# A change to a kernel

A Trainium2 kernel in Tile. Each change is traced through the code before it is run; then its result is given, and at the end why.

## The reference

~~~python
import jax, jax.numpy as jnp
from jax import lax
import numpy as np
D_MODEL = 2048
BATCH = 1
SEQ = 256
DEPTH = 1
CHUNK = 64
HEAD_DIM = 128
MIX_WIDTH = D_MODEL
N_HEADS_FOX = MIX_WIDTH // (2 * HEAD_DIM)
N_HEADS_SB = MIX_WIDTH // (2 * HEAD_DIM)
WIDTH_FOX = N_HEADS_FOX * HEAD_DIM
WIDTH_SB = N_HEADS_SB * HEAD_DIM
IN_COLS = 3 * WIDTH_FOX + N_HEADS_FOX + 3 * WIDTH_SB
D_FF = ((8 * D_MODEL // 3 + 255) // 256) * 256
CONV_WIDTH = 3
Q_BLOCK = 128
EPS = 1e-6
kernel_name = "fox_stickbreak_hybrid_convffn"
def rms_norm(x, g):
    x32 = x.astype(jnp.float32)
    y = x32 * lax.rsqrt(jnp.mean(x32 * x32, axis=-1, keepdims=True) + EPS)
    return (y * g.astype(jnp.float32)).astype(x.dtype)
def to_heads(t, n_heads):
    b, s, _ = t.shape
    return t.reshape(b, s, n_heads, HEAD_DIM).transpose(0, 2, 1, 3)
def from_heads(t):
    b, h, s, d = t.shape
    return t.transpose(0, 2, 1, 3).reshape(b, s, h * d)
def to_blocks(t):
    b, h, s = t.shape[:3]
    nb = s // Q_BLOCK
    t = t.reshape((b, h, nb, Q_BLOCK) + t.shape[3:])
    return jnp.moveaxis(t, 2, 0)
def from_blocks(t):
    nb, b, h, qb, d = t.shape
    return jnp.moveaxis(t, 0, 2).reshape(b, h, nb * qb, d)
def forgetting_attention(q, k, v, c):
    s_len = k.shape[2]
    scale = HEAD_DIM ** -0.5
    k_pos = jnp.arange(s_len)
    k32 = k.astype(jnp.float32)
    c32 = c.astype(jnp.float32)
    def block(args):
        qi, ci, bi = args
        logits = jnp.einsum('bhqd,bhkd->bhqk', qi.astype(jnp.float32), k32) * scale
        logits = logits + ci[..., None] - c32[:, :, None, :]
        q_pos = bi * Q_BLOCK + jnp.arange(Q_BLOCK)
        mask = k_pos[None, :] <= q_pos[:, None]
        logits = jnp.where(mask, logits, -jnp.inf)
        p = jax.nn.softmax(logits, axis=-1)
        return jnp.einsum('bhqk,bhkd->bhqd', p.astype(v.dtype), v)
    nb = s_len // Q_BLOCK
    out = lax.map(block, (to_blocks(q), to_blocks(c32), jnp.arange(nb)))
    return from_blocks(out)
def stick_breaking_attention(q, k, v):
    s_len = k.shape[2]
    scale = HEAD_DIM ** -0.5
    k_pos = jnp.arange(s_len)
    k32 = k.astype(jnp.float32)
    def block(args):
        qi, bi = args
        z = jnp.einsum('bhqd,bhkd->bhqk', qi.astype(jnp.float32), k32) * scale
        q_pos = bi * Q_BLOCK + jnp.arange(Q_BLOCK)
        mask = k_pos[None, :] < q_pos[:, None]
        log_beta = jax.nn.log_sigmoid(z)
        log_one_minus = jnp.where(mask, log_beta - z, 0.0)
        key_axis = log_one_minus.ndim - 1
        suffix = lax.cumsum(log_one_minus, axis=key_axis, reverse=True) - log_one_minus
        weights = jnp.where(mask, jnp.exp(log_beta + suffix), 0.0)
        return jnp.einsum('bhqk,bhkd->bhqd', weights.astype(v.dtype), v)
    nb = s_len // Q_BLOCK
    out = lax.map(block, (to_blocks(q), jnp.arange(nb)))
    return from_blocks(out)
def hybrid_mixer(h, w_in_l, b_forget_l, q_norm_l, k_norm_l, out_norm_fox_l, out_norm_sb_l, w_out_l):
    proj = h @ w_in_l
    splits = [WIDTH_FOX, 2 * WIDTH_FOX, 3 * WIDTH_FOX, 3 * WIDTH_FOX + N_HEADS_FOX,
              3 * WIDTH_FOX + N_HEADS_FOX + WIDTH_SB, 3 * WIDTH_FOX + N_HEADS_FOX + 2 * WIDTH_SB]
    qa, ka, va, fa, qb, kb, vb = jnp.split(proj, splits, axis=-1)
    qa = rms_norm(to_heads(qa, N_HEADS_FOX), q_norm_l)
    ka = rms_norm(to_heads(ka, N_HEADS_FOX), k_norm_l)
    log_f = jax.nn.log_sigmoid((fa + b_forget_l).astype(jnp.float32))
    c = jnp.cumsum(log_f, axis=1).transpose(0, 2, 1)
    out_a = forgetting_attention(qa, ka, to_heads(va, N_HEADS_FOX), c)
    out_b = stick_breaking_attention(to_heads(qb, N_HEADS_SB), to_heads(kb, N_HEADS_SB),
                                     to_heads(vb, N_HEADS_SB))
    merged = jnp.concatenate([rms_norm(from_heads(out_a), out_norm_fox_l),
                              rms_norm(from_heads(out_b), out_norm_sb_l)], axis=-1)
    return merged @ w_out_l
def conv_ffn(h, w_up_l, conv_w_l, conv_b_l, w_down_l):
    u = h @ w_up_l
    c = u.shape[-1]
    u = lax.conv_general_dilated(
        u, conv_w_l[:, None, :].astype(u.dtype), window_strides=(1,),
        padding=[(CONV_WIDTH - 1, 0)], dimension_numbers=('NWC', 'WIO', 'NWC'),
        feature_group_count=c) + conv_b_l
    gate, val = jnp.split(u, 2, axis=-1)
    return (jax.nn.silu(gate) * val) @ w_down_l
def setup_inputs(seed: int = 0) -> dict:
    key = jax.random.key(seed)
    ks = jax.random.split(key, 14)
    nrm = jax.random.normal
    f32 = jnp.float32
    return {
        "x": nrm(ks[0], (BATCH, SEQ, D_MODEL), f32),
        "attn_norm": 1.0 + 0.02 * nrm(ks[1], (DEPTH, D_MODEL), f32),
        "w_in": nrm(ks[2], (DEPTH, D_MODEL, IN_COLS), f32) * D_MODEL ** -0.5,
        "b_forget": 3.0 + 0.5 * nrm(ks[3], (DEPTH, N_HEADS_FOX), f32),
        "q_norm": 1.0 + 0.02 * nrm(ks[4], (DEPTH, HEAD_DIM), f32),
        "k_norm": 1.0 + 0.02 * nrm(ks[5], (DEPTH, HEAD_DIM), f32),
        "out_norm_fox": 1.0 + 0.02 * nrm(ks[6], (DEPTH, WIDTH_FOX), f32),
        "out_norm_sb": 1.0 + 0.02 * nrm(ks[7], (DEPTH, WIDTH_SB), f32),
        "w_out": nrm(ks[8], (DEPTH, MIX_WIDTH, D_MODEL), f32) * MIX_WIDTH ** -0.5,
        "ffn_norm": 1.0 + 0.02 * nrm(ks[9], (DEPTH, D_MODEL), f32),
        "w_up": nrm(ks[10], (DEPTH, D_MODEL, 2 * D_FF), f32) * D_MODEL ** -0.5,
        "conv_w": nrm(ks[11], (DEPTH, CONV_WIDTH, 2 * D_FF), f32) * CONV_WIDTH ** -0.5,
        "conv_b": 0.02 * nrm(ks[12], (DEPTH, 2 * D_FF), f32),
        "w_down": nrm(ks[13], (DEPTH, D_FF, D_MODEL), f32) * D_FF ** -0.5,
    }
def reference(x, attn_norm, w_in, b_forget, q_norm, k_norm, out_norm_fox, out_norm_sb,
              w_out, ffn_norm, w_up, conv_w, conv_b, w_down):
    for layer in range(DEPTH):
        h = rms_norm(x, attn_norm[layer])
        x = x + hybrid_mixer(h, w_in[layer], b_forget[layer], q_norm[layer], k_norm[layer],
                             out_norm_fox[layer], out_norm_sb[layer], w_out[layer])
        h = rms_norm(x, ffn_norm[layer])
        x = x + conv_ffn(h, w_up[layer], conv_w[layer], conv_b[layer], w_down[layer])
    return x
_drawn_inputs = setup_inputs
def setup_inputs(seed=0):
    import zlib
    import numpy as np
    out = dict(_drawn_inputs(seed))
    spreads = {}
    factors = {'q_norm': 6.291,
     'k_norm': 5.396,
     'out_norm_fox': 5.074,
     'out_norm_sb': 5.313,
     'ffn_norm': 4.844,
     'conv_b': 5.169}
    for name, (base, spread) in spreads.items():
        noise = np.random.default_rng([zlib.crc32(name.encode()), seed]).standard_normal(out[name].shape)
        drawn = base * np.exp(spread * noise) if base else spread * noise
        out[name] = __import__('jax').numpy.asarray(drawn.astype(out[name].dtype))
    for name, factor in factors.items():
        out[name] = (out[name] * factor).astype(out[name].dtype)
    return out
~~~

## The kernel

This version passes the check below. Parts that the changes do not touch are left out, as marked.

~~~python
from collections import deque
from contextlib import ExitStack, nullcontext
import concourse.bass as bass
import concourse.tile as tile
from concourse import mybir
from concourse._compat import with_exitstack
F32 = mybir.dt.float32
F32R = mybir.dt.float32r
AF = mybir.ActivationFunctionType
ALU = mybir.AluOpType
AX = mybir.AxisListType
P = 128
D = 2048
S = 256
NT = S // P
KT = D // P
HD = 128
NH = 8
WF = NH * HD
IN_COLS = 6 * WF + NH
DFF = 5632
NFT = DFF // P
EPS = 1e-6
BIG = -1.0e30
QSCALE = HD ** -0.5
C_ID, C_TRI, C_ONE = (P * i for i in range(3))
C_MF = 3 * P
C_MS, C_NTRI, C_NONE = (C_MF + P * i for i in range(1, 4))
C_COLS = C_MF + 4 * P
AHEAD = 200
WINDOW = 2
FFN_PARTS = [(max(f, 0), f + 8) for f in range(-4, NFT - 4, 8)]
# ... lines 33 to 52 left out
):
# ... lines 54 to 58 left out
    const = ctx.enter_context(tc.tile_pool(name="const", bufs=1))
    big = ctx.enter_context(tc.tile_pool(name="big", bufs=1))
    small = ctx.enter_context(tc.tile_pool(name="small", bufs=4))
    psa = ctx.enter_context(tc.tile_pool(name="psa", bufs=2, space=bass.MemoryType.PSUM))
    psb = ctx.enter_context(tc.tile_pool(name="psb", bufs=2, space=bass.MemoryType.PSUM))
    def f32(t):
        return t.bitcast(F32)
    NC2 = 2 * NFT
    cs = const.tile([P, C_MF], F32, name="cs")
    prow = const.tile([50, P], F32, name="prow")
    bf = const.tile([P, NH], F32, name="bf")
    x2 = big.tile([P, NT, D], F32, name="x2", tag="x2")
    xt = [x2[:, t, :] for t in range(NT)]
    xp = xf.rearrange("(t p) d -> p t d", p=P)
    def load_x(k, n):
        nc.sync.dma_start(x2[:, :, k * P : (k + n) * P], xp[:, :, k * P : (k + n) * P])
# ... lines 75 to 77 left out
    def load_parameters(masks):
        r0 = KT
        for src, n in (
            (ffn_norm, KT), (out_norm_fox, NH), (out_norm_sb, NH), (q_norm, 1), (k_norm, 1)
        ):
            nc.sync.dma_start(prow[r0 : r0 + n, :], src[0].rearrange("(n p) -> n p", p=P))
            r0 += n
        nc.sync.dma_start(cs[:, P:], cst[:, P:C_MF])
        nc.sync.dma_start(masks, cst[:, C_MF:])
        nc.sync.dma_start(bf, b_forget.to_broadcast([P, NH]))
    def rsqrt(out_, ss, scale, n):
        a = small.tile([P, n], F32, name="rs_a", tag=f"rs_a{n}")
        y = small.tile([P, n], F32, name="rs_y", tag=f"rs_y{n}")
        u = small.tile([P, n], F32, name="rs_u", tag=f"rs_u{n}")
        dve.tensor_scalar(a, ss, scale, EPS, op0=ALU.mult, op1=ALU.add)
        act.activation(y, a, AF.Ln)
        act.activation(y, y, AF.Exp, scale=-0.5)
        dve.tensor_tensor(u, a, y, op=ALU.mult)
        dve.tensor_tensor(u, u, y, op=ALU.mult)
        dve.tensor_scalar(u, u, -0.5, 1.5, op0=ALU.mult, op1=ALU.add)
        dve.tensor_tensor(out_, y, u, op=ALU.mult)
    pcol = const.tile([P, 50], F32, name="pcol")
    ga = const.tile([P, KT], F32, name="ga")
# ... lines 101 to 103 left out
    def columns(dst, rows, n):
        pp = psb.tile([P, 512], F32, name="pp", tag="t")
        nc.tensor.transpose(pp[:, :n], rows, ident[:n, :n])
        dve.tensor_copy(dst, pp[:, :n])
    hT = big.tile([P, KT, 2, S], F32R, name="hT")
    def transposed_split(k, g, n=2):
        ps = psb.tile([P, 2, S], F32, name="ps_x", tag="t")
# ... lines 111 to 124 left out
    def sums_of_squares(ss, c, tiles=range(NT)):
        for t in tiles:
            junk = late.tile([P, 512], F32, name="junk", tag="raw", bufs=4)
            act.activation(junk, xt[t][:, c * 512 : (c + 1) * 512], AF.Square, accum_out=ss[:, t, c : c + 1])
    def token_factors(ss, n, diagonal=True):
        rstd = const.tile([P, NT], F32, name=f"rstd{n}")
        ssum = small.tile([P, NT], F32, name="ssum", tag="ssum")
        dve.tensor_reduce(ssum, ss, axis=AX.X, op=ALU.add)
        rsqrt(rstd, ssum, 1.0 / D, NT)
        dg = []
        for t in range(NT if diagonal else 0):
            dg.append(small.tile([P, P], F32, name="dg", tag="dg", bufs=2))
            dve.tensor_scalar(dg[t], ident, rstd[:, t : t + 1], None, op0=ALU.mult)
        return rstd, dg
    def in_every_partition(dg, n, pool):
        R = pool.tile([P, S], F32, name=f"R{n}")
        pr = psb.tile([P, S], F32, name="pr", tag="t")
        for t in range(NT):
            nc.tensor.matmul(pr[:, t * P : (t + 1) * P], ones, dg[t], start=t == 0, stop=t == NT - 1)
        dve.tensor_copy(R, pr)
        return R
    waiting = deque()
    def step():
        for g in list(waiting)[:WINDOW]:
            if next(g, g) is g:
                waiting.remove(g)
    def finish():
        while waiting:
            step()
    def load(src):
        raw = wraw.tile([P, 2048], F32, name="w_raw", tag="w_raw")
        a, b = src.shape[1:]
        nc.sync.dma_start(raw[:, : a * b].rearrange("p (a b) -> p a b", a=a), src)
        return raw
    def split(raw, a, b):
        hi = whi.tile([P, 2048], F32R, name="w_hi", tag="w_hi")
        lo = wlo.tile([P, 2048], F32R, name="w_lo", tag="w_lo")
        n = a * b
        act.copy(hi[:, :n], raw[:, :n])
        dve.tensor_tensor(lo[:, :n], raw[:, :n], f32(hi[:, :n]), op=ALU.subtract)
        return (
            hi[:, :n].rearrange("p (a b) -> p a b", a=a),
            lo[:, :n].rearrange("p (a b) -> p a b", a=a),
        )
    def weights(src, a, b):
        with tc.high_priority(offset=AHEAD):
            return split(load(src), a, b)
    def rows_of(w, k0, n, c0, cols):
        return w[k0 * P : (k0 + n) * P, c0 : c0 + cols].rearrange("(k p) c -> p k c", p=P)
    def in_three(accs, parts, n, lhs, starts, stops, more=False):
        hi, lo = parts
        order = [(i, l, hi) for i in range(n) for l in range(2)] + [(i, 0, lo) for i in range(n)]
        for j, (i, l, r) in enumerate(order):
            for t, o in enumerate(accs):
                nc.tensor.matmul(
                    o, lhs(i, l, t), r[:, i, :], start=starts and j == 0,
                    stop=stops and j == 3 * n - 1, skip_group_check=more,
                )
    def of_half(h, part, t):
        return h[:, part, t * P : (t + 1) * P]
    def token_major(lhs, w, k0, nk, c0, cols):
        acc = psa.tile([P, NT, 512], F32, name="acc", tag="acc")
        for k in range(0, nk, 4):
            parts = weights(rows_of(w, k0 + k, 4, c0, cols), 4, cols)
            in_three(
                [acc[:, t, :cols] for t in range(NT)], parts, 4,
                lambda i, part, t: of_half(lhs(k + i), part, t), k == 0, k + 4 == nk,
            )
            step()
        return acc
    def from_features(acc, parts, kh, n=8):
# ... lines 196 to 211 left out
    def feature_major(w, c0, pool, tag):
        acc = pool.tile([P, 2, 512], F32, name="pu", tag=tag)
        for kh in range(2):
            from_features(acc, weights(rows_of(w, 8 * kh, 8, c0, 2 * P), 8, 2 * P), kh)
            step()
        return acc
    def summed(pool, acc, tag, **kw):
        t2 = pool.tile([P, 2, S], F32, name="t2", tag=tag, **kw)
        with tc.high_priority(offset=2 * AHEAD):
            act.copy(t2, acc[:, :, S:])
            dve.tensor_tensor(t2, acc[:, :, :S], t2, op=ALU.add)
        return t2
    with ExitStack() as actx:
        at = actx.enter_context(tc.tile_pool(name="at", bufs=1))
        pss = actx.enter_context(tc.tile_pool(name="pss", bufs=2, space=bass.MemoryType.PSUM))
        tmp = actx.enter_context(tc.tile_pool(name="tmp", bufs=2))
        wraw = actx.enter_context(tc.tile_pool(name="wraw", bufs=3))
        whi = actx.enter_context(tc.tile_pool(name="whi", bufs=2))
        wlo = actx.enter_context(tc.tile_pool(name="wlo", bufs=2))
        late = actx.enter_context(tc.tile_pool(name="late", bufs=1))
        def project(c0, cols):
            return token_major(lambda k: hT[:, k], wi, 0, KT, c0, cols)
        def scaled(dst, ps, t):
            act.activation(dst, ps, AF.Identity, scale=rstd1[:, t : t + 1])
        def to_heads(dst, rows, t, scale):
            ps = psb.tile([P, 4, P], F32, name="ps_h", tag="t")
            for h in range(4):
                nc.tensor.transpose(ps[:, h, :], rows[:, h * HD : (h + 1) * HD], ident)
            full, hi, lo = dst[t]
            for o in (full, hi):
                if o is not None:
                    act.activation(o, ps, AF.Identity, scale=scale)
            if lo is not None:
                dve.scalar_tensor_tensor(lo, ps, scale, f32(hi), op0=ALU.mult, op1=ALU.subtract)
        def fox_rows(acc, dst, g, steps=2):
            rows = []
            for t in range(NT):
                raw = late.tile([P, 512], F32, name="raw", tag="raw", bufs=4)
                scaled(raw, acc[:, t, :], t)
                rows.append(raw)
            for t in range(NT):
                raw = rows[t]
                r3 = raw.rearrange("p (h d) -> p h d", h=4)
                sq = late.tile([P, 512], F32, name="sq", tag="raw", bufs=4)
                dve.tensor_tensor(sq, raw, raw, op=ALU.mult)
                ss = small.tile([P, 4], F32, name="ss", tag="ss")
                dve.tensor_reduce(ss, sq.rearrange("p (h d) -> p h d", h=4), axis=AX.X, op=ALU.add)
                r = small.tile([P, 4], F32, name="r", tag="r")
                rsqrt(r, ss, 1.0 / HD, 4)
# ... lines 261 to 266 left out
        oT = [late.tile([P, 2, S], F32R, name=f"oT{h}") for h in range(NH)]
        vA_low = late.tile([P, WF], F32R, name="vA_low", tag="two_heads")
        done = []
        ssq = [late.tile([P, S], F32, name=f"ssq{i}") for i in range(2)]
        def attended(po, h, g, group):
            if len(done) == NH:
                two = late.tile([P, 2, 2, S], F32R, name="oT89", tag="two_heads")
                oT.extend([two[:, 0], two[:, 1]])
                oT.extend(late.tile([P, 2, S], F32R, name=f"oT{i}") for i in range(NH + 2, 2 * NH - 4))
# ... lines 276 to 280 left out
            dve.scalar_tensor_tensor(
                o[:, 1, :], po, g[:, h : h + 1], f32(o[:, 0, :]), op0=ALU.mult, op1=ALU.subtract
            )
            if h == 0:
                act.activation(ssq[group], po, AF.Square)
            else:
                sq = tmp.tile([P, S], F32, name="osq", tag="t1", bufs=3)
                act.activation(sq, po, AF.Square)
                dve.tensor_tensor(ssq[group], ssq[group], sq, op=ALU.add)
        zeros = at.tile([P, S], mybir.dt.bfloat16, name="zeros")
        dve.memset(zeros, 0.0)
# ... lines 292 to 296 left out
        idle = pss.tile([P, S], F32, name="idle", tag="s")
        def keep_busy(n):
            for _ in range(n):
                nc.tensor.matmul(idle, zeros[:, :P], zeros, start=True, stop=True)
        ss1 = const.tile([P, NT, 4], F32, name="ss1")
        def opening():
            acc = psa.tile([P, NT, 512], F32, name="acc", tag="acc")
            pairs = [[(0, 1), (1, 1)]] + [[(0, 2)]] * 7
            raws, parts = [], []
            def load_w(c, which=None, queue=nc.sync):
                if c == len(raws):
                    raw = wraw.tile([P, 2048], F32, name="w_raw", tag="w_raw")
                    raws.extend([raw[:, :1024], raw[:, 1024:]])
                for i, n in [(which, 1)] if which is not None else [(0, 2)]:
                    queue.dma_start(
                        raws[c][:, i * 512 : (i + n) * 512].rearrange("p (a b) -> p a b", a=n),
                        rows_of(wi, 2 * c + i, n, 0, 512),
                    )
            def split_w(c):
                hi = whi.tile([P, 2048], F32R, name="w_hi", tag="w_hi")
                lo = wlo.tile([P, 2048], F32R, name="w_lo", tag="w_lo")
                parts.append([t[:, :1024].rearrange("p (a b) -> p a b", a=2) for t in (hi, lo)])
                for i, n in pairs[c]:
                    cols = slice(i * 512, (i + n) * 512)
                    if c == i == 0:
                        dve.tensor_copy(hi[:, cols], raws[c][:, cols])
                        for k in range(2):
                            transposed_split(k, ga, 1)
                    else:
                        act.copy(hi[:, cols], raws[c][:, cols])
                    dve.tensor_tensor(
                        lo[:, cols], raws[c][:, cols], f32(hi[:, cols]), op=ALU.subtract
                    )
            def multiply(c, i, n, high):
                hi, lo = (p[:, i : i + n] for p in parts[c])
                order = [(j, l, hi) for j in range(n) for l in range(2)] if high else [(j, 0, lo) for j in range(n)]
                for m, (j, l, r) in enumerate(order):
                    for t in range(NT):
                        nc.tensor.matmul(
                            acc[:, t, :], of_half(hT[:, 2 * c + i + j], l, t), r[:, j, :],
                            start=high and c == i == m == 0, stop=not high and c == 7 and m == n - 1,
                        )
            load_x(0, 2)
# ... lines 340 to 357 left out
            def behind(c):
                transposed_split(2 * c + 2, ga)
                split_w(c + 1)
            multiply(0, 0, 1, True)
            multiply(0, 1, 1, True)
            behind(0)
            sums_of_squares(ss1, 0, [0])
            multiply(0, 0, 1, False)
            multiply(0, 1, 1, False)
            for c in range(1, 8):
                if c < 7:
                    behind(c)
                sums_of_squares(ss1, c // 2, [c % 2])
                if c == 2:
                    load_w(6)
                    load_w(7)
                multiply(c, 0, 2, True)
                multiply(c, 0, 2, False)
            return acc
        with tc.high_priority(offset=AHEAD), tc.manual_schedule(
# ... lines 378 to 380 left out
        masks = late.tile([P, 4 * P], F32, name="masks", tag="raw", bufs=4)
        load_parameters(masks)
        rstd1, _ = token_factors(ss1, 1, diagonal=False)
        columns(pcol, prow, 50)
        masksR = at.tile([P, 4 * P], F32R, name="masksR")
# ... lines 386 to 391 left out
        gq = const.tile([P, 1], F32, name="gq")
        dve.tensor_scalar(gq, g_q, QSCALE, None, op0=ALU.mult)
        low = big.tile([P, 2, 16 * P], F32R, name="low", tag="x2")
        scored = []
        def of_four(t):
            return t.rearrange("p (h s) -> p h s", h=4)
        def full_tile(name):
            return at.tile([P, 4, P], F32, name=name, tag="full", bufs=4)
        def high_tile(name):
            return at.tile([P, 4, S], F32R, name=name, tag="high", bufs=2)
        def fox_queries(half):
            hi, lo = (of_four(low[:, half, 4 * P * i : 4 * P * (i + 1)]) for i in range(2))
            return (full_tile(f"qA{half}"), None, None), (None, hi, lo)
        def fox_keys(half):
            hi, lo = high_tile(f"kA{half}"), of_four(low[:, half, 8 * P :])
            return (full_tile(f"kA{half}_0"), hi[:, :, :P], lo[:, :, :P]), (None, hi[:, :, P:], lo[:, :, P:]), (hi, lo)
        def of_parts(o, a, b, start, stop):
            for i, (j, k) in enumerate(((0, 0), (0, 1), (1, 0))):
                nc.tensor.matmul(o, a[j], b[k], start=start and i == 0, stop=stop and i == 2)
        qT0 = fox_queries(0)
        waiting.append(fox_rows(acc_q0, qT0, gq, 4))
        step()
        vA = (at.tile([P, WF], F32R, name="vA"), vA_low, at.tile([P, WF], F32, name="vA_t1"))
        def values(dst, acc):
            hi, lo, rest = dst
            scaled(hi, acc[:, 0, :], 0)
            scaled(rest, acc[:, 1, :], 1)
            dve.scalar_tensor_tensor(
                lo, acc[:, 0, :], rstd1[:, 0:1], f32(hi), op0=ALU.mult, op1=ALU.subtract
            )
        lf = at.tile([P, NT, NH], F32, name="lf")
        for j in range(3):
            acc = project(2 * WF + 344 * j, 344)
            n = 344 if j < 2 else 336
            for t in range(NT):
                if j == 2:
                    dve.scalar_tensor_tensor(
                        lf[:, t, :], acc[:, t, 336:344], rstd1[:, t : t + 1], bf,
                        op0=ALU.mult, op1=ALU.add,
                    )
            values([v[:, 344 * j : 344 * j + n] for v in vA], acc[:, :, :n])
        c_of = at.tile([P, NT, NH], F32, name="c_of")
        minus_c = [at.tile([P, 4, S], F32, name=f"minus_c{i}", tag=f"minus_c{i}") for i in range(2)]
        dram = actx.enter_context(tc.tile_pool(name="dram", bufs=1, space=bass.MemoryType.DRAM))
        c_rows = dram.tile([NH, S], F32, name="c_rows")
        def gates():
            la = tmp.tile([P, NT, NH], F32, name="la", tag="la")
            act.activation(la, lf, AF.Abs)
            act.activation(la, la, AF.Exp, scale=-1.0)
            act.activation(la, la, AF.Ln, bias=1.0)
            dve.scalar_tensor_tensor(lf, lf, 0.0, la, op0=ALU.min, op1=ALU.subtract)
            yield
            pc = psb.tile([P, NT, NH], F32, name="pc", tag="t")
            nc.tensor.matmul(pc[:, 0, :], tri, lf[:, 0, :], start=True, stop=False)
            nc.tensor.matmul(pc[:, 1, :], ones, lf[:, 0, :], start=False, stop=False)
            nc.tensor.matmul(pc[:, 1, :], tri, lf[:, 1, :], start=False, stop=True)
            dve.tensor_copy(c_of, pc)
            yield
            pr = psb.tile([P, S], F32, name="pcr", tag="t")
            for t in range(NT):
                nc.tensor.transpose(pr[:NH, t * P : (t + 1) * P], c_of[:, t, :], ident)
            mine = tmp.tile([P, S], F32, name="mine", tag="t1", bufs=3)
# ... lines 454 to 460 left out
        def weighted(v, hs, w):
            wp, w1 = w
            po = psb.tile([P, S], F32, name="ps_o", tag="t")
            for i, (j, k) in enumerate(((0, 0), (0, 1), (1, 0))):
                nc.tensor.matmul(po, v[j][:, hs], wp[:, k], start=i == 0, stop=False)
            nc.tensor.matmul(po[:, P:], v[2][:, hs], w1, start=False, stop=True)
            return po
        def weights_tiles(name):
            return (
                tmp.tile([P, 2, S], F32R, name=name, tag="pT"),
                tmp.tile([P, P], F32, name=f"{name}1", tag="pT1"),
            )
        def fox_head(h, qT, kT, first):
# ... lines 474 to 476 left out
            ps = pss.tile([P, 3, P], F32, name="ps_s", tag="s")
            s0, s1 = ps[:, 0, :], ps[:, 1:3, :].rearrange("p a b -> p (a b)")
            j = h % 4
            nc.tensor.matmul(s0, qT[0][0][:, j, :], kT[0][0][:, j, :], start=True, stop=False)
            of_parts(s1, [t[:, j, :] for t in qT[1][1:]], [t[:, j, :] for t in kT[2]], False, True)
            scored.append(h)
            pr = tmp.tile([P, 3, P], F32, name="pr", tag="pr")
            p0, p1 = pr[:, 0, :], pr[:, 1:3, :].rearrange("p a b -> p (a b)")
            for o, s, t in ((p0, s0, 0), (p1, s1, 1)):
                dve.scalar_tensor_tensor(
                    o, minus_c[h // 4][:, h % 4, : (t + 1) * P], c_of[:, t, h : h + 1], s, op0=ALU.add, op1=ALU.add
                )
            diagonal = pr[:, 0::2, :]
            dve.tensor_tensor(diagonal, diagonal, mask2, op=ALU.add)
            nm = small.tile([P, NT], F32, name="nm", tag="nm")
            dve.tensor_reduce(nm[:, 0:1], p0, axis=AX.X, op=ALU.max, negate=True)
            dve.tensor_reduce(nm[:, 1:2], p1, axis=AX.X, op=ALU.max, negate=True)
            l = small.tile([P, NT], F32, name="l", tag="l")
            act.activation(p0, p0, AF.Exp, bias=nm[:, 0:1], accum_out=l[:, 0:1])
            act.activation(p1, p1, AF.Exp, bias=nm[:, 1:2], accum_out=l[:, 1:2])
            rl = small.tile([P, NT], F32, name="rl", tag="rl")
            dve.reciprocal(rl, l)
            dve.tensor_scalar(p0, p0, rl[:, 0:1], None, op0=ALU.mult)
            dve.tensor_scalar(p1, p1, rl[:, 1:2], None, op0=ALU.mult)
            yield
            yield
            pt = pss.tile([P, 3, P], F32, name="ps_p", tag="s")
# ... lines 504 to 508 left out
            act.copy(pT1, pt[:, 2, :])
            dve.tensor_tensor(pT[:, 1], pt0, f32(pT[:, 0]), op=ALU.subtract)
            yield
            attended(weighted(vA, slice(h * HD, (h + 1) * HD), (pT, pT1)), h, g_fox, 0)
        for half in range(2):
            if half:
                qT = fox_queries(1)
                waiting.append(fox_rows(project(512, 512), qT, gq))
                step()
            else:
                qT = qT0
            kT = fox_keys(half)
# ... lines 521 to 526 left out
        R1 = at.tile([P, S], F32, name="R1")
        row1 = dram.tile([NT, P], F32, name="row1")
        for t in range(NT):
            nc.gpsimd.dma_start(row1[t : t + 1, :].rearrange("t p -> p t"), rstd1[:, t : t + 1])
        nc.gpsimd.dma_start(R1, row1.rearrange("t p -> (t p)").unsqueeze(0).to_broadcast([P, S]))
        def sb_heads(c0, scale, parts):
            heads = []
            for i in range(0, 4, 2):
                acc = feature_major(wi, c0 + i * P, psa, "acc")
                t2 = summed(tmp, acc, "t2", bufs=1)
                dve.scalar_tensor_tensor(
# ... lines 538 to 542 left out
                act.copy(full, t2[:, :, P:])
                dve.tensor_tensor(lo, some, f32(hi), op=ALU.subtract)
                heads.extend((full[:, j, :], hi[:, j, :], lo[:, j, :]) for j in range(2))
            return heads
        def last_rows(name, n):
            return [late.tile([P, 4 * P], F32R, name=name, tag="raw", bufs=4) for _ in range(n)]
        def sb_queries(half):
            places = []
            def parts(i):
                if not places:
                    assert scored[:4] == [0, 1, 2, 3]
                    lows = last_rows("q1_low", 2) if half else [low[:, 0, 4 * P * j : 4 * P * (j + 1)] for j in range(2)]
                    places.extend((full_tile(f"qB{half}_1"), high_tile(f"qB{half}"), lows))
                full, hi, lows = places
                return full[:, i : i + 2, :], hi[:, i : i + 2, :], lows[i // 2].rearrange("p (h s) -> p h s", h=2)
            return sb_heads(B0 + 512 * half, QSCALE, parts)
        def sb_keys(half):
            places = []
            def parts(i):
                if not places:
                    two = last_rows("k1_parts", 2) if half else [low[:, 0, 4 * P * j : 4 * P * (j + 1)] for j in (2, 3)]
                    places.extend((full_tile(f"kB{half}_1"), *(of_four(t) for t in two)))
                return tuple(o[:, i : i + 2, :] for o in places)
            return sb_heads(B0 + WF + 512 * half, 1.0, parts)
        def sb_head(h, qT, kT, v):
            (q1, *q), (k1, *k) = qT[h % 4], kT[h % 4]
            ps = pss.tile([P, 3, P], F32, name="ps_z", tag="s")
            z0, z1 = ps[:, 0:2, :].rearrange("p a b -> p (a b)"), ps[:, 2, :]
            zz = ps.rearrange("p a b -> p (a b)")
            mm = nc.tensor.matmul
            of_parts(z0, k, q, True, False)
            mm(z1, k1, q1, start=False, stop=True)
            scored.append(NH + h)
            e = tmp.tile([P, 3 * P], F32, name="e", tag="pr")
# ... lines 577 to 579 left out
            sp = tmp.tile([P, 3, P], F32, name="sp", tag="sp", bufs=1)
            diagonal = sp[:, 0::2, :]
            sp = sp.rearrange("p a b -> p (a b)")
            dve.scalar_tensor_tensor(sp, zz, 0.0, e, op0=ALU.max, op1=ALU.add)
            dve.tensor_tensor(diagonal, diagonal, limit2, op=ALU.min)
            sps = tmp.tile([P, 2, 3 * P], F32R, name="sps", tag="sps")
            act.copy(sps[:, 0, :], sp)
            dve.tensor_tensor(sps[:, 1, :], sp, f32(sps[:, 0, :]), op=ALU.subtract)
            yield
            for i in range(2):
                s = sps[:, i, :]
                mm(zz, ntri[:, :P], s, start=False, stop=False, skip_group_check=True)
                mm(ps[:, 1, :], ntri[:, P:], s[:, 2 * P :], start=False, stop=i == 1, skip_group_check=True)
            e = tmp.tile([P, 3, P], F32, name="e", tag="pr")
            act.activation(e, ps, AF.Exp)
# ... lines 595 to 598 left out
            dve.tensor_tensor(w1, e[:, 2, :], limit, op=ALU.min)
            dve.tensor_tensor(w[:, 1], e0, f32(w[:, 0]), op=ALU.subtract)
            yield
            attended(weighted(v, slice((h % 4) * HD, (h % 4 + 1) * HD), (w, w1)), h, g_sb, 1)
        for half in range(2):
# ... lines 604 to 607 left out
            v = [
                at.tile([P, 512], dt, name=f"{name}{half}", tag=tag, bufs=1)
# ... lines 610 to 614 left out
        ss2 = const.tile([P, NT, 4], F32, name="ss2")
        def next_rows(c):
            for k in range(4 * c, 4 * c + 4, 2):
                transposed_split(k, g_ffn)
            yield
        for group in range(2):
            rg = const.tile([P, NT], F32, name=f"rg{group}")
            if group == 1:
                finish()
            for c in range(4):
                acc = token_major(lambda k: oT[group * NH + k], wo, group * NH, NH, 512 * c, 512)
                if group == c == 0:
                    assert scored[: NH + 4] == list(range(NH + 4))
                    x2 = big.tile([P, NT, D], F32, name="x2", tag="x2")
# ... lines 629 to 631 left out
                if c == 0:
                    pg = psb.tile([P, NT], F32, name="pg", tag="t")
# ... lines 634 to 639 left out
                for t in range(NT):
                    xs = xt[t][:, c * 512 : (c + 1) * 512]
                    dve.scalar_tensor_tensor(
                        xs, acc[:, t, :], rg[:, t : t + 1], xs, op0=ALU.mult, op1=ALU.add
                    )
                if group == 1:
# ... lines 646 to 648 left out
    ccol = const.tile([P, 4, NC2], F32, name="ccol")
    wlo = ctx.enter_context(tc.tile_pool(name="wlo2", bufs=3))
    whi = ctx.enter_context(tc.tile_pool(name="whi2", bufs=3))
    wraw = ctx.enter_context(tc.tile_pool(name="wraw2", bufs=4))
    wsum = ctx.enter_context(tc.tile_pool(name="wsum", bufs=1))
    ff = ctx.enter_context(tc.tile_pool(name="ff", bufs=2))
    fu = ctx.enter_context(tc.tile_pool(name="fu", bufs=1))
    psf = ctx.enter_context(tc.tile_pool(name="psf", bufs=2, space=bass.MemoryType.PSUM))
    crow = ff.tile([NC2, 4, P], F32, name="crow", tag="val", bufs=1)
    nc.sync.dma_start(crow[:, :3, :], conv_w[0].rearrange("w (n p) -> n w p", p=P))
    nc.sync.dma_start(crow[:, 3, :], conv_b[0].rearrange("(n p) -> n p", p=P))
    up = [fu.tile([P, 2, 2 + S], F32, name=f"up{i}") for i in range(2)]
# ... lines 661 to 663 left out
    def parameters():
        pc = psb.tile([P, 4, NC2], F32, name="pcc", tag="t")
        for i in range(4):
            nc.tensor.transpose(pc[:, i, :], crow[:, i, :], ident[:NC2, :NC2])
        dve.tensor_copy(ccol, pc)
    steps = []
    def new_step(load, sums, prepare, matmuls, follow=None):
        steps.append((load, sums, prepare, matmuls, follow))
    class Part:
        def __init__(self, f_lo, f_hi):
            self.f_lo, self.f_hi = f_lo, f_hi
            self.pairs, self.gates, self.sums = [], [], []
    def convolved(ps, f0, tag, bufs):
        u = up[f0 // 2 % 2 ^ (f0 >= NFT)]
        yield
        t2 = ff.tile([P, 2, S], F32, name="t2", tag="t2")
        act.copy(t2, ps[:, :, S:])
        dve.tensor_tensor(t2, ps[:, :, :S], t2, op=ALU.add)
        R = tokens[0].unsqueeze(1).to_broadcast([P, 2, S])
        dve.tensor_tensor(u[:, :, 2:], t2, R, op=ALU.mult)
        yield
        yield
        a = ff.tile([P, 2, S], F32, name=tag, tag=tag, bufs=bufs)
        taps = [ff.tile([P, 2, S], F32, name="tap", tag="t2") for _ in range(2)]
# ... lines 688 to 700 left out
        for tap in taps:
            dve.tensor_tensor(a, a, tap, op=ALU.add)
        return a
    def gate_follows(part, ps, f0):
        a = yield from convolved(ps, f0, "gate", 4)
        yield
        act.activation(a, a, AF.Silu)
        part.gates.append(a)
    T5, S2, S4, T7 = (0, 1), (1, 1), (1, 0), (0, 0)
    def val_follows(part, ps, f0):
        a = yield from convolved(ps, NFT + f0, "val", 1)
        gate = part.gates[(f0 - part.f_lo) // 2]
        dve.tensor_tensor(gate, gate, a, op=ALU.mult)
        yield
        g2 = ff.tile([P, 2, 2, S], F32R, name="g2", tag="g2", bufs=7)
        act.copy(g2[:, 0], gate)
        yield
        dve.tensor_tensor(g2[:, 1], gate, f32(g2[:, 0]), op=ALU.subtract)
        part.pairs.append(g2)
        if part.f_hi == NFT:
            return
        half = (part.f_hi - part.f_lo) // 4
        n = len(part.pairs) - 1 - half
        if n >= 0:
            g1, g2 = part.gates[n], part.gates[n + half]
            a11, a21 = g1[:, :, :P], g1[:, :, P:]
            a12, a22 = g2[:, :, :P], g2[:, :, P:]
            dve.tensor_tensor(a11, a11, a21, op=ALU.subtract)
            dve.tensor_tensor(a21, a21, a22, op=ALU.subtract)
            dve.scalar_tensor_tensor(a22, a11, -1.0, a22, op0=ALU.mult, op1=ALU.subtract)
            dve.tensor_tensor(a12, a12, a22, op=ALU.add)
        if n == half - 1:
            both = [(part.gates[n], part.gates[n + half]) for n in range(half)]
            yield
            for gs in both:
                s = ff.tile([P, 2, 2, 2, S], F32R, name="s", tag="s")
                for i, g in enumerate(gs):
                    act.copy(s[:, 0, i], g)
                part.sums.append(s)
            yield
            for s, gs in zip(part.sums, both):
                for i, g in enumerate(gs):
                    dve.tensor_tensor(s[:, 1, i], g, f32(s[:, 0, i]), op=ALU.subtract)
    def up_pieces(part, f0, follows):
        c0 = f0 * P + (DFF if follows is val_follows else 0)
        cell = []
        def piece(kh):
            mem = {}
            def loads():
                mem["raw"] = load(rows_of(wu, 8 * kh, 8, c0, 2 * P))
            def prepare():
                mem["parts"] = split(mem["raw"], 8, 2 * P)
            def matmuls():
                if kh == 0:
                    cell.append(psa.tile([P, 2, 512], F32, name="pu", tag="acc"))
                from_features(cell[0], mem["parts"], kh, 8 if c0 else 4)
            new_step(loads, None, prepare, matmuls, (lambda: follows(part, cell[0], f0)) if kh else None)
        piece(0)
        yield
        piece(1)
        yield
    def added(c, ps, t, op=ALU.add, final=False, n=512):
        xs = xt[t][:, c : c + n]
        dve.tensor_tensor(xs, xs, ps, op=op)
        if final:
            nc.sync.dma_start(of[t * P : (t + 1) * P, c : c + n], xs)
        yield
    def down_in_seven(part, c0):
        nk = (part.f_hi - part.f_lo) // 2
        w11, w12, w21, w22 = (
            rows_of(wd, part.f_lo + nk * h, nk, c0 + i * 512, 512) for h in range(2) for i in range(2)
        )
        mem = {}
        def of_pairs(h, t):
            return lambda i, p, _: part.pairs[(nk * h + i) // 2][:, p, i % 2, t * P : (t + 1) * P]
        def of_sums(q):
            n, t = q
            return lambda i, p, _: part.sums[i // 2][:, p, n, i % 2, t * P : (t + 1) * P]
        def plus(into, src):
            nc.gpsimd.dma_start(
                mem[into][:, : nk * 512].rearrange("p (a b) -> p a b", a=nk), src, accum_op=ALU.add
            )
        def product(bank, new, lhs, weights, to, op=ALU.add, load_=None, sums=None, then=None):
            t, h = to
            def loads():
                for name, src in load_ or ():
                    mem[name] = load(src)
            def prepare():
                mem["parts", bank, to] = split(mem[weights], nk, 512)
                if then:
                    then()
            def matmuls():
                if new:
                    pool, tag = (psf, "a") if bank == "bank_a" else (psb, "t")
                    mem[bank] = pool.tile([P, 512], F32, name=bank, tag=tag)
                in_three([mem[bank]], mem["parts", bank, to], nk, lhs(), new, True, more=not new)
            new_step(
                loads, sums, prepare, matmuls,
                lambda: added(c0 + 512 * h, mem[bank], t, op),
            )
        def sum_of(a, b, into, then=None):
            def sums():
                if into not in mem:
                    mem[into] = wsum.tile([P, 2048], F32, name="w_sum", tag="w_sum")
                w, x, y = (mem[m][:, : nk * 512] for m in (into, a, b))
                dve.tensor_tensor(w, x, y, op=ALU.add)
                if then:
                    then()
            return sums
        product("bank_a", True, lambda: of_pairs(0, 0), "11", (0, 0), load_=[("11", w11)])
        yield
        product("bank_c", True, lambda: of_pairs(1, 0), "21", (0, 0), load_=[("21", w21)])
        yield
        product("bank_b", True, lambda: of_sums(T5), "w", (1, 1), load_=[("12", w12)], sums=sum_of("11", "12", "w", lambda: plus("12", w22)))
        yield
        product("bank_a", False, lambda: of_sums(S2), "w", (0, 1), ALU.subtract, [("22", w22)], sum_of("w", "22", "w"), lambda: plus("w", w21))
        yield
        product("bank_a", False, lambda: of_sums(T7), "12", (1, 1), ALU.subtract)
        yield
        product("bank_b", False, lambda: of_sums(S4), "22", (0, 1))
        yield
        product("bank_a", False, lambda: of_pairs(1, 1), "w", (1, 0))
        yield
    def down_plain(part, c):
        n = (part.f_hi - part.f_lo) // 4
        ends = c == D - 512
        sizes = [(0, 0, 512), (1, 0, 256), (1, 256, 256)] if ends else [(t, 0, 512) for t in range(NT)]
        cells = []
        def piece(kh):
            mem = {}
            def loads():
                mem["raw"] = load(rows_of(wd, part.f_lo + 4 * kh, 4, c, 512))
            def prepare():
                mem["parts"] = split(mem["raw"], 4, 512)
            def product(some):
                hi, lo = mem["parts"]
                order = [(i, l, hi) for i in range(4) for l in range(2)] + [(i, 0, lo) for i in range(4)]
                for j, (i, l, r) in enumerate(order):
                    g = part.pairs[2 * kh + i // 2][:, :, i % 2]
                    for (t, c0, cols), o in some:
                        nc.tensor.matmul(
                            o, of_half(g, l, t), r[:, i, c0 : c0 + cols],
                            start=kh == 0 and j == 0, stop=kh == n - 1 and j == 11,
                        )
            def matmuls():
                if kh == 0 and ends:
                    for i, (_, _, cols) in enumerate(sizes):
                        pool, tag = (psf, "a") if i < 2 else (psb, "t")
                        cells.append(pool.tile([P, 512], F32, name="bank_a", tag=tag)[:, :cols])
                elif kh == 0:
                    acc = psa.tile([P, NT, 512], F32, name="acc", tag="acc")
                    cells.extend(acc[:, t, :] for t in range(NT))
                both = list(zip(sizes, cells))
                for some in [[b] for b in both] if ends and kh == n - 1 else [both]:
                    product(some)
            def follow():
                for (t, c0, cols), o in zip(sizes, cells):
                    yield from added(c + c0, o, t, final=True, n=cols)
            new_step(loads, None, prepare, matmuls, follow if kh == n - 1 else None)
        for kh in range(n):
            piece(kh)
            yield
    last = None
    for f_lo, f_hi in FFN_PARTS:
        part = Part(f_lo, f_hi)
        pieces = [
            p for f in range(f_lo, f_hi, 2) for follows in (gate_follows, val_follows)
            for p in [up_pieces(part, f, follows)] * 2
        ]
        behind = deque(g for c in (0, 1024) for g in [down_in_seven(last, c)] * 7 if last)
        for i, piece in enumerate(pieces):
            next(piece)
            if i >= 16 - 14 and behind:
                next(behind.popleft())
        last = part
    for c in (0, 1024):
        halves = [down_plain(last, c + i * 512) for i in range(2)]
        for g in halves + halves:
            next(g)
    ctx.enter_context(
        tc.manual_schedule(
            engines={mybir.EngineType.PE, mybir.EngineType.DVE, mybir.EngineType.Activation, mybir.EngineType.SP}
        )
    )
    LOAD, SUM, SPLIT = 6, 4, 2
    following = []
    def follow():
        following[:] = [g for g in following if next(g, g) is not g]
    for n in range(-LOAD, len(steps) + 8):
        def at(ahead, what):
            if 0 <= n + ahead < len(steps) and steps[n + ahead][what]:
                return steps[n + ahead][what]()
        with tc.high_priority(offset=2 * AHEAD) if n < 0 else nullcontext():
            at(LOAD, 0)
            follow()
# ... lines 896 to 908 left out
def _constants():
    import numpy as np
    c = np.zeros((P, C_COLS), np.float32)
    i, j = np.arange(P)[:, None], np.arange(P)[None, :]
    c[:, C_ID : C_ID + P] = i == j
    c[:, C_TRI : C_TRI + P] = i <= j
    c[:, C_ONE : C_ONE + P] = 1.0
    c[:, C_NTRI : C_NTRI + P] = np.where(i >= j, -1.0, 0.0)
    c[:, C_NONE : C_NONE + P] = -1.0
    c[:, C_MF : C_MF + P] = np.where(j > i, BIG, 0.0)
    c[:, C_MS : C_MS + P] = np.where(i >= j, 0.0, -BIG)
    return c
_INS = [
# ... lines 922 to 924 left out
_OUTS = [((1, S, D), "float32")]
def kernel(**inputs):
# ... lines 927 to 930 left out
    from concourse.bass_utils import run_bass_kernel_spmd as _run
    nc = _bacc.Bacc("TRN2", target_bir_lowering=False, num_devices=1)
    given = {name: _np.ascontiguousarray(inputs[name]) for name in _INS}
    given["cst"] = _constants()
    arrays, args = {}, []
    for name, a in given.items():
        arrays[f"in_{name}_dram"] = a
        args.append(nc.dram_tensor(f"in_{name}_dram", a.shape, _mybir.dt.from_np(a.dtype), kind="ExternalInput").ap())
    for i, (shape, dtype) in enumerate(_OUTS):
        dt = _mybir.dt.from_np(_np.dtype(dtype))
        args.append(nc.dram_tensor(f"out_{i}_dram", shape, dt, kind="ExternalOutput").ap())
# ... lines 942 to 947 left out
~~~

## The check

Each version is built for the chip and then run in the instruction-level simulator with its race detector on. The run must end, and the outputs must be finite and agree with the reference within bounds. A version can fail by a data race, a semaphore race, a deadlock, NaN or inf, wrong values, a read of memory that it has not written, or a refusal by the build. The simulator fills memory that was never written with NaN and refuses most reads of bytes that still belong to an earlier tile. Tile gives a tile its slot at its first write; tiles of one tag take their slots in the order in which the code first writes them, while other ready work may be reordered; a deadlock over slots is found when the kernel is built.

## Change 1, to the kernel above

~~~diff
--- before.py
+++ after.py
@@ -717,8 +717,6 @@
         yield
         dve.tensor_tensor(g2[:, 1], gate, f32(g2[:, 0]), op=ALU.subtract)
         part.pairs.append(g2)
-        if part.f_hi == NFT:
-            return
         half = (part.f_hi - part.f_lo) // 4
         n = len(part.pairs) - 1 - half
         if n >= 0:
@@ -765,7 +763,7 @@
         if final:
             nc.sync.dma_start(of[t * P : (t + 1) * P, c : c + n], xs)
         yield
-    def down_in_seven(part, c0):
+    def down_in_seven(part, c0, final=False):
         nk = (part.f_hi - part.f_lo) // 2
         w11, w12, w21, w22 = (
             rows_of(wd, part.f_lo + nk * h, nk, c0 + i * 512, 512) for h in range(2) for i in range(2)
@@ -780,7 +778,7 @@
             nc.gpsimd.dma_start(
                 mem[into][:, : nk * 512].rearrange("p (a b) -> p a b", a=nk), src, accum_op=ALU.add
             )
-        def product(bank, new, lhs, weights, to, op=ALU.add, load_=None, sums=None, then=None):
+        def product(bank, new, lhs, weights, to, op=ALU.add, load_=None, sums=None, then=None, ends=False):
             t, h = to
             def loads():
                 for name, src in load_ or ():
@@ -796,7 +794,7 @@
                 in_three([mem[bank]], mem["parts", bank, to], nk, lhs(), new, True, more=not new)
             new_step(
                 loads, sums, prepare, matmuls,
-                lambda: added(c0 + 512 * h, mem[bank], t, op),
+                lambda: added(c0 + 512 * h, mem[bank], t, op, final and ends),
             )
         def sum_of(a, b, into, then=None):
             def sums():
@@ -809,17 +807,17 @@
             return sums
         product("bank_a", True, lambda: of_pairs(0, 0), "11", (0, 0), load_=[("11", w11)])
         yield
-        product("bank_c", True, lambda: of_pairs(1, 0), "21", (0, 0), load_=[("21", w21)])
+        product("bank_c", True, lambda: of_pairs(1, 0), "21", (0, 0), load_=[("21", w21)], ends=True)
         yield
         product("bank_b", True, lambda: of_sums(T5), "w", (1, 1), load_=[("12", w12)], sums=sum_of("11", "12", "w", lambda: plus("12", w22)))
         yield
         product("bank_a", False, lambda: of_sums(S2), "w", (0, 1), ALU.subtract, [("22", w22)], sum_of("w", "22", "w"), lambda: plus("w", w21))
         yield
-        product("bank_a", False, lambda: of_sums(T7), "12", (1, 1), ALU.subtract)
-        yield
-        product("bank_b", False, lambda: of_sums(S4), "22", (0, 1))
-        yield
-        product("bank_a", False, lambda: of_pairs(1, 1), "w", (1, 0))
+        product("bank_a", False, lambda: of_sums(T7), "12", (1, 1), ALU.subtract, ends=True)
+        yield
+        product("bank_b", False, lambda: of_sums(S4), "22", (0, 1), ends=True)
+        yield
+        product("bank_a", False, lambda: of_pairs(1, 1), "w", (1, 0), ends=True)
         yield
     def down_plain(part, c):
         n = (part.f_hi - part.f_lo) // 4
@@ -845,7 +843,7 @@
             def matmuls():
                 if kh == 0 and ends:
                     for i, (_, _, cols) in enumerate(sizes):
-                        pool, tag = (psf, "a") if i < 2 else (psb, "t")
+                        pool, tag = ((psa, "acc"), (psf, "a"), (psb, "t"))[i]
                         cells.append(pool.tile([P, 512], F32, name="bank_a", tag=tag)[:, :cols])
                 elif kh == 0:
                     acc = psa.tile([P, NT, 512], F32, name="acc", tag="acc")
@@ -873,10 +871,10 @@
             if i >= 16 - 14 and behind:
                 next(behind.popleft())
         last = part
-    for c in (0, 1024):
-        halves = [down_plain(last, c + i * 512) for i in range(2)]
-        for g in halves + halves:
-            next(g)
+    seven = down_in_seven(last, 0, final=True)
+    halves = [down_plain(last, 1024 + i * 512) for i in range(2)]
+    for g in "0ss0s1ssss1":
+        next(seven if g == "s" else halves[int(g)])
     ctx.enter_context(
         tc.manual_schedule(
             engines={mybir.EngineType.PE, mybir.EngineType.DVE, mybir.EngineType.Activation, mybir.EngineType.SP}
~~~

### Trace

1. The diff, in its order.
 - `val_follows`: the early `return` for `f_hi == NFT` goes, so the last part also rewrites `part.gates` and makes `part.sums` (tag "s").
 - `down_in_seven` gains `final`; `product` gains `ends`; `added` gets `final and ends`, which selects the output DMA.
 - `ends=True` on the bank_c, T7, S4 and last products.
 - `down_plain`: cell 0 of the split case moves from psf "a" to psa "acc", cell 1 stays in psf, cell 2 stays in psb "t".
 - Tail: columns 0-1023 by seven products, 1024 and 1536 plain, order "0ss0s1ssss1".

2. Trips. `FFN_PARTS` is (0,4),(4,12),(12,20),(20,28),(28,36),(36,44). The last part has nk=4, half=2, 4 pairs and 4 gates. The string holds seven "s", two "0" and two "1". `down_in_seven` has 7 yields and `down_plain` has n = 8//4 = 2, so every `next` meets a yield. Columns 0-1023, 1024-1535 and 1536-2047 are each covered once.

3. Positions, with the last up piece as 0: the previous part's last product is 1, A0=2, s0=3, s1=4, A1=5, s2=6, B0=7, s3=8, s4=9, s5=10, s6=11, B1=12. Loads run 6 earlier, sums 4 earlier, splits 2 earlier. Lines 896 to 908 are left out, so the order of sum, split and matmul inside an iteration is unseen.

4. Are `part.pairs` filled in time? Before the change, plain 0 had its second piece at position 4 and read pairs 2 and 3. Now s1 at 4 reads pairs 2 and 3 through `of_pairs(1, 0)`, A1 reads them at 5, and A0 and s0 read pairs 0 and 1. No pair is wanted earlier than in the passing order.

5. Are `part.sums` filled in time for T5 at 6? Elsewhere T5 comes 8 (after the first part) or 9 positions after the last up piece, so this is two or three tighter. After `part.pairs.append(g2)` the generator needs one more `next` to append the high halves and one more for the low halves. The passing order had the append done by the matmuls of 4. The visible `follow()` advances every generator at least once per iteration, so the highs exist by 5 and the lows by 6. `follow()` stands ahead of the unseen lines that must hold the matmuls. T5 finds both, with no slack guaranteed.

6. Does rewriting the gates harm anything? n=0 pairs gates 0 and 2, n=1 gates 1 and 3. Each gate has already been multiplied and split into its own g2 tile when its turn comes, and g2 is a separate tile. Tag "gate" has 4 buffers and no later gate is written. Tag "s" has 2 buffers; the previous part's last reader is S4 at -1, before the new first write. g2 has 7 buffers and nothing follows the four pairs.

7. w_raw, 4 buffers. Allocations and last readers by iteration: A0 -4 to 0, "11" -3 to 2, "21" -2 to 2, A1 -1 to 3, "12" 0 to 7, B0 1 to 5, "22" 2 to 8, B1 6 to 10. At 0, "12" is a fifth tile and waits for A0's split, traced in iteration 0. B0 and "22" wait for "11" and "21", both ended in iteration 2 by a sum that needs "12" and a split of "21". Those inputs are earlier on the SP queue. A cycle would need a later SP instruction; the output DMAs come no earlier than iteration 5 and no load up to iteration 2 depends on them. The steady alternation has the same fifth-tile waits at "12", the next up load and "22". No cycle.

8. w_sum has one buffer. The previous `w` is last split at -1; the new one is first written at 2. T5's split is at 4, and the sum `w + 22` for s3 is also at 4. In the steady order d2 and d3 are also two positions apart, so that same-iteration pair has the same order. S2's split at 6 is followed by `plus("w", w21)`, read at 9. `plus("12", w22)` is traced at 2 after the sum that reads "12", and is read by the split at 7. "22" loads at 2, is summed at 4 and split at 8. All values are the ones the products want. whi and wlo keep one split per step, two ahead, with 3 buffers.

9. PSUM: psa 2×2 banks, psb 2, psf 2, total 8. A0 takes a psa slot and B0's cell 0 the other, whose up accumulator has its reads early in `convolved`. A [P,512] tile in tag "acc" only takes a slot sized to the larger tile. psf: s0's bank_a holds one slot through s6; B0's cell 1 takes the slot of the previous bank_a, last used at 1 and read after it. psb: bank_c from 4, bank_b from 6, then B0's cell 2 needs bank_c's slot, whose only read is the follow of s1 before 7. bank_b keeps its slot through s5. With the old choice for cells 0 and 1, psf would have needed a third slot; the diff avoids it.

10. Consecutive products on one bank: s3 at 8 and s4 at 9 both accumulate in bank_a, where formerly an up piece stood between. Can s4's matmul be traced before s3's `added` read? `added` does its DVE read on its first `next`. If step 8's generator joins `following` in iteration 8, the visible `follow()` of iteration 9 reads first, and dependency tracking holds the matmul behind it. The appending line is left out; the printed `follow()` position supports this order. Reopening a bank with start=False accumulates because its `has_written` bits stay set, as the Trainium skill's PSUM page states; no other group opens in that bank.

11. Final writes. (0,0) receives s0 and s1, DMA at s1. (1,1) receives T5 and T7, DMA at T7. (0,1) receives S2 and S4, DMA at S4. (1,0) receives s6 only. Each `ends` is the last contribution, and the previous part's additions are all traced before. `added(c, ps, t, op, final)` matches the positional signature. `ends` in `down_plain` is a different local name.

12. Numerics: one more part of the same kind uses sums and differences with high and low halves, as four parts already do; the rounding grows little.

13. Weighing: no certain fault is met. The riskiest access is `part.sums` at T5, closed by the `follow()` in every iteration counted from the passing read of pair 3 at position 4; next is s4's reuse of bank_a, resting partly on unseen lines. The forecast is a pass.

Verdict before the run: it passes the check (chance of passing: 87 in 100).

### Result

The version passed the check.

## Why change 1 passed

A near version gave wrong values:

~~~text
output 0 (1, 256, 2048): relative error 1.988e-01 (under 2e-2 is asked for); farthest at (0, 214, 636): -31.440208435058594 for -1.0410938262939453
~~~

From that version to this one:

~~~diff
--- before.py
+++ after.py
@@ -874,5 +874,5 @@
     seven = down_in_seven(last, 0, final=True)
     halves = [down_plain(last, 1024 + i * 512) for i in range(2)]
-    for g in "0ss01sssss1":
+    for g in "0ss0s1ssss1":
         next(seven if g == "s" else halves[int(g)])
     ctx.enter_context(
~~~

The easiest place to break is the shared tile `mem["w"]`. T5 must split `"11"` plus `"12"` from it before `sum_of("w", "22", "w")` overwrites it with the operand for S2.

`LOAD, SUM, SPLIT = 6, 4, 2` puts a product's sum four steps ahead of its matmuls and its split two ahead. Counting the last up piece as 0, `"0ss0s1ssss1"` puts T5 at 6 and S2 at 8. T5's split and S2's sum both fall in iteration 4. That is the spacing of the passing loop, where up pieces alternate with the seven products. The order inside the iteration is in left-out lines, but the earlier parts already depend on it.

The near version, `"0ss01sssss1"`, puts T5 at 7 and S2 at 8. S2's sum still falls in iteration 4, but T5's split moves to 5. T5 therefore multiplies by a `w` that already includes `"22"`. Tile orders the accesses as written, so the result is finite and wrong rather than a race. The message names token 214 and column 636: token half 1, column half 1, the `(1, 1)` quarter that T5 feeds. Its value is -31.44 for -1.04. The cause is derived from the code; the message gives only the place and size, which fit it.

The trace in hindsight. The forecast was right. Step 8 decided it: it put T5's split and S2's sum both at iteration 4 and matched them to the steady loop. It did not say that a distance of one would break the value, and step 13 ranked `part.sums` and the reuse of bank_a as the risks, leaving `w` out.

Step 12 is false in "as four parts already do": `FFN_PARTS` has six entries, and the five before the last already ran `down_in_seven`.

Steps 3, 5, 8 and 10 rested partly on the left-out loop body. The pass settles, for the simulator, the doubts over `part.sums` at T5, over bank_a at S2 and T7, and over the split and sum order within one iteration. The chip was not run.

To carry over. When software-pipelined products that overwrite one shared operand tile are reordered, compare the distance between neighbouring products with the gap between the sum and split stages: here `SUM - SPLIT` is 2, and a distance of 1 lets the next sum precede the split that needs the old value.
